# A change to a kernel

A Trainium2 kernel in raw Bass. Each change is traced through the code before it is run; then its result is given, and at the end why.

## The inputs

From the reference program:

~~~python
D_MODEL = 1024
BATCH = 1
SEQ = 512
DEPTH = 2
DEC_BATCH = 8
DEC_SEQ = 1
PAST_LEN = 4096
PAGE_SIZE = 128
MLA_HEADS = 8
Q_RANK = 384
KV_RANK = 256
NOPE_DIM = 64
ROPE_DIM = 32
V_DIM = 64
MLA_WIDTH = MLA_HEADS * V_DIM
ROPE_THETA = 10000.0
Q_BLOCK = 128
GMLP_GROUPS = 8
GMLP_CHUNK = 128
GMLP_WIDTH = 512
GMLP_GDIM = GMLP_WIDTH // GMLP_GROUPS
GLA_HEADS = 4
GLA_DK = 64
GLA_DV = 128
GLA_KW = GLA_HEADS * GLA_DK
GLA_VW = GLA_HEADS * GLA_DV
GLA_GATE_RANK = 16
GLA_TAU = 16.0
GLA_CHUNK = 64
N_BRANCH = 3
D_FF = ((8 * D_MODEL // 3 + 255) // 256) * 256
IN_SPLITS = (Q_RANK, KV_RANK, ROPE_DIM, GMLP_WIDTH, GMLP_WIDTH, GLA_KW, GLA_KW, GLA_VW,
             GLA_GATE_RANK, GLA_VW, N_BRANCH * D_MODEL)
D_IN = sum(IN_SPLITS)
kernel_name = 'hybrid_mla_gmlp_gla_decoder_step'
~~~

The reference program's inputs, by name, type and shape:

~~~text
x_prompt: float32 [1, 512, 1024]
x_sample: float32 [8, 1, 1024]
cache_ckv: float32 [2, 320, 128, 256]
cache_krope: float32 [2, 320, 128, 32]
state_gla: float32 [2, 8, 4, 64, 128]
page_table: int32 [8, 32]
g_mix: float32 [2, 1024]
w_in: float32 [2, 1024, 6320]
g_q: float32 [2, 384]
w_uq: float32 [2, 384, 8, 96]
g_kv: float32 [2, 256]
w_uk: float32 [2, 256, 8, 64]
w_uv: float32 [2, 256, 8, 64]
g_v: float32 [2, 512]
b_v: float32 [2, 512]
w_s: float32 [2, 8, 128, 128]
b_s: float32 [2, 8, 128]
w_a2: float32 [2, 16, 256]
b_a: float32 [2, 256]
g_gla: float32 [2, 128]
w_pa: float32 [2, 512, 1024]
w_pb: float32 [2, 512, 1024]
w_pc: float32 [2, 512, 1024]
w_o: float32 [2, 1024, 1024]
g_ffn: float32 [2, 1024]
w_gu: float32 [2, 1024, 5632]
w_down: float32 [2, 2816, 1024]
g_final: float32 [1024]
~~~

## The kernel

This version passes the check below. Parts that the changes do not touch are left out, as marked.

~~~python
import numpy as np
from contextlib import ExitStack
import concourse.bass as bass
from concourse import mybir
F32, F32R, BF16, I32 = mybir.dt.float32, mybir.dt.float32r, mybir.dt.bfloat16, mybir.dt.int32
ALU, ACT, AX = mybir.AluOpType, mybir.ActivationFunctionType, mybir.AxisListType
D, TP, TS, DEPTH, DEC = 1024, 512, 8, 2, 8
T, HT = TP + TS, (TP + TS) // 2
KD = D // 128
PAGE, NPG = 128, 32
H, QR, KVR, NOPE, ROPE = 8, 384, 256, 64, 32
GW, GH, GV = 512, 4, 128
# ... lines 13 to 21 left out
G_MIX, G_Q, G_KV, G_V, B_V, B_A, G_GLA, G_FFN, G_FIN = 0, 8, 11, 13, 17, 21, 23, 24, 32
# ... lines 23 to 79 left out
    def mark(self, key, event=None, by=1):
        sem = self.sem(key)
        self.count[key] += by
        self.last = (key, self.count[key])
        if event is not None:
            assert event not in self.at, event
            self.at[event] = self.last
        return sem, by
    def upto(self, event, turn=None):
        key, value = self.known[event] if self.known else ("x_loaded", 16)
        if turn is not None and self.known:
            value = turn * self.known["total " + key] + value
        return self.sem(key), value
    def own(self):
        key, value = self.last or ("x_loaded", 0)
        return self.sem(key), value
def plan():
    groups, slabs = ["n1"], []
    def lin(*names):
        for n in names:
            groups.append(n)
            slabs.append((n, n))
# ... lines 102 to 116 left out
    for j in range(4):
        if j < 3:
            qk(j + 1)
        for h in (2 * j, 2 * j + 1):
            groups.extend([f"pt{h}a", f"pt{h}b"])
        for h in (2 * j, 2 * j + 1):
            groups.append(f"o{h}")
            if j < 3:
                groups.extend([f"s{h + 2}a", f"s{h + 2}b"])
    groups.extend(["ql", "qr"])
    for g in range(2):
        groups.extend([f"S{g}n", f"pt{g}n", f"O{g}n"])
        for c in range(9):
            now, last = c < 8, c > 0
            groups.extend([f"rt{g}{c}", f"ct{g}{c}0", f"ct{g}{c}1"] if now else [])
            groups.extend([f"pt{g}{c - 1}"] if last else [])
            groups.extend([f"S{g}{c}", f"ct{g}{c}2", f"ct{g}{c}3"] if now else [])
            groups.extend([f"O{g}{c - 1}"] if last else [])
        groups.extend([f"Ot{g}", f"oh{g}"])
    lin(*[f"v{i}" for i in range(4)], *[f"u{i}" for i in range(4)])
    groups.extend(["wsT", "bm", "bv", "vt01", "vt23", "vs"] + [f"mx{i}" for i in range(4)])
# ... lines 138 to 147 stand in the diff
    lin("wo0", "wo1")
    groups.append("n2")
    lin(*[f"wo{m}" for m in range(2, 8)])
    for f in range(KF):
        lin(f"gt{f}", f"up{f}")
    for m in range(8):
        groups.append(f"dn{m}")
        slabs.extend((f"dn{m}{i}", f"dn{m}") for i in range(3))
    return groups, slabs
def places(groups):
    at, before, held, turn = {}, {}, {}, 0
    for g in groups:
# ... lines 160 to 171 left out
        else:
            banks = [2 * turn, 2 * turn + 1]
            turn = (turn + 1) % 4
        at[g] = banks[0]
        before[g] = sorted({held[b] for b in banks if b in held}, key=groups.index)
# ... lines 177 to 195 left out
def trunk(nc, a, known):
    groups, slabs = plan()
    first_bank, before = places(groups)
    si = {n: i for i, (n, _) in enumerate(slabs)}
    stack = ExitStack()
    with stack:
        S = Signals(nc, stack, known)
        mark, upto, own = S.mark, S.upto, S.own
        cursor = [(nc.sbuf_base + 31) // 32 * 32]
        top = [0]
        def sb(name, shape, dt=F32):
            size = int(np.prod(shape[1:])) * mybir.dt.size(dt)
            t = nc.alloc_sbuf_tensor_at(name, shape, dt, offset=cursor[0])
            cursor[0] += (size + 31) // 32 * 32
            top[0] = max(top[0], cursor[0])
            return t
        xT = sb("xT", [128, KD, T])
        hh, hl = sb("hh", [128, KD, T], F32R), sb("hl", [128, KD, T], F32R)
# ... lines 214 to 218 left out
        var, rs0, rs = sb("var", [128, T]), sb("rs0", [128, T]), sb("rs", [128, T])
# ... lines 220 to 226 left out
        gn = sb("gn", [128, 40])
# ... lines 228 to 264 left out
        cursor[0] = attn
# ... lines 266 to 275 left out
        cursor[0] -= 2048
# ... lines 277 to 282 left out
        cursor[0] = after_a
        brh[1], brl[1] = sb("hbh", [128, 4, T], F32R), sb("hbl", [128, 4, T], F32R)
        after_b = cursor[0]
# ... lines 286 to 288 left out
        vtok = sb("vtok", [128, 4, 512])
        tri = sb("tri", [128, 128])
        vso = sb("vso", [8, 512])
# ... lines 292 to 303 stand in the diff
        cursor[0] += 2080 - 1536
        bB = sb("bB", [128, TP])
        efs, ebl = sb("efs", [128, TS]), sb("ebl", [128, 4])
# ... lines 307 to 309 left out
        cursor[0] -= 8192
        Vsel = sb("Vsel", [8, 2, DEC, 128])
        AT, atmp = sb("AT", [128, 2, 4, 128]), sb("atmp", [128, 2, 4, 128])
        cursor[0] -= 4096
# ... lines 314 to 318 left out
        ee, qe, ke = [ee, rs0[:, 0:TP]], [qe, var[:, 0:TP]], [ke, rs[:, 0:TP]]
        cursor[0] = after_c
# ... lines 321 to 323 left out
        cursor[0] = fixed
        fh, fl = sb("fh", [128, KF, T], F32R), sb("fl", [128, KF, T], F32R)
        fsig = [sb(f"fsig{i}", [128, T]) for i in range(2)]
        cursor[0] = fixed
# ... lines 328 to 330 left out
        def bank(g, b=0):
            return PS[:, first_bank[g] + b, :]
        def pair(g, n=HT):
            s = first_bank[g]
            return PS[:, s:s + 2, 0:n]
        def halves(ap):
            return ap.rearrange("p (a b) -> p a b", a=2)
# ... lines 338 to 412 left out
        def _(dve):
            S.last = None
            split = [0]
            def weights(i):
                while split[0] <= min(i + AHEAD, len(slabs) - 1):
                    k = split[0]
                    name = slabs[k][0]
                    dve.wait_ge(*upto(f"whi {k}"))
                    lo = split_views(name, wl[k % W_RING], raw[k % RAW_RING])
                    hi = split_views(name, wh[k % W_RING], raw[k % RAW_RING])
                    for n, ((dl, r), (dh, _)) in enumerate(zip(lo, hi)):
                        dve.wait_ge(*own())
                        ins = dve.tensor_tensor(dl, r, dh.bitcast(F32), ALU.subtract)
                        if n == len(lo) - 1:
                            ins.then_inc(*mark("w_low_ready", f"wlo {k}"))
                    split[0] += 1
# ... lines 429 to 435 left out
            def rsqrt(c, width, eps):
                dve.wait_ge(*upto(f"pe {c}"))
                dve.wait_ge(*own())
                dve.tensor_scalar(halves(var[:, :]), pair(c), 1.0 / width, eps, ALU.mult, ALU.add).then_inc(*mark("var_ready", f"free {c}"))
                dve.wait_ge(*upto(f"rs0 {c}"))
                dve.wait_ge(*own())
                dve.tensor_tensor(rs[:, :], rs0[:, :], rs0[:, :], ALU.mult).then_inc(*mark("dve_step"))
                dve.wait_ge(*own())
                dve.wait_ge(*own())
                dve.scalar_tensor_tensor(rs[:, :], rs[:, :], -0.5, var[:, :], ALU.mult, ALU.mult).then_inc(*mark("dve_step"))
                dve.wait_ge(*own())
                dve.wait_ge(*own())
                dve.scalar_tensor_tensor(rs[:, :], rs[:, :], 1.5, rs0[:, :], ALU.add, ALU.mult).then_inc(*mark("dve_step"))
# ... lines 449 to 453 left out
            def normed(n, src, gain, dh, dl, prefix, place=None):
                pend = []
                for k in range(n):
                    y = place(k) if place else ynext()[:, :]
                    dve.wait_ge(*own())
                    dve.scalar_tensor_tensor(y, src(k), gn[:, gain + k:gain + k + 1], rs[:, :], ALU.mult, ALU.mult).then_inc(*mark("value_ready", f"y {prefix}{k}"))
# ... lines 460 to 494 left out
            with dve.Fori(0, DEPTH) as l:
# ... lines 496 to 508 left out
                dve.tensor_tensor(halves(krt[:, :]), pair("krA"), halves(rotk[:, 0, :]), ALU.mult).then_inc(*mark("dve_evac", "free krA"))
# ... lines 510 to 512 left out
                dve.tensor_tensor(halves(krot[:, :]), pair("krB"), halves(rotk[:, 1, :]), ALU.mult).then_inc(*mark("dve_evac", "free krB"))
# ... lines 514 to 516 left out
                dve.tensor_tensor(krot[:, :], krt[:, :], krot[:, :], ALU.add).then_inc(*mark("value_ready", "krot"))
# ... lines 518 to 534 left out
                def qk(j):
                    weights(si[f"q{j}"])
                    for e in range(2):
# ... lines 538 to 541 left out
                        dve.tensor_tensor(halves(y[:, :]), pair(f"q{h}"), halves(rot[:, e, :]), ALU.mult).then_inc(*mark("value_ready", f"y q{h}"))
# ... lines 543 to 549 left out
                def maxima(h):
# ... lines 551 to 562 left out
                    dve.tensor_reduce(mx[e][:, 1:2], bank(f"s{h}b")[:, 0:256], AX.X, ALU.max).then_inc(*mark("dve_step"))
                    dve.wait_ge(*own())
                    dve.wait_ge(*own())
                    dve.tensor_scalar(nmx[e][:, :], mx[e][:, :], -SC, None, ALU.mult).then_inc(*mark("value_ready", f"nmx {h}"))
                def normalise(h):
# ... lines 568 to 570 left out
                    dve.reciprocal(rrec[e][:, :], rsum[e][:, :]).then_inc(*mark("dve_step"))
                    dve.wait_ge(*own())
                    for n, i in enumerate((0, 1, 2, 3)):
# ... lines 574 to 577 left out
                        if n == 3:
                            ins.then_inc(*mark("value_ready", f"P {h}"))
# ... lines 580 to 608 left out
                dve.memset(qrz[:, :, :, :], 0.0).then_inc(*mark("dve_step"))
# ... lines 610 to 625 left out
                for g in range(2):
# ... lines 627 to 632 left out
                    dve.tensor_reduce(ms[1][:, :], sn[:, :], AX.X, ALU.max).then_inc(*mark("dve_step"))
                    dve.wait_ge(*own())
                    dve.wait_ge(*own())
                    dve.tensor_scalar(nms[:, 1:2], ms[1][:, :], -SC, None, ALU.mult).then_inc(*mark("value_ready", f"nms {g}n"))
# ... lines 637 to 641 left out
                    dve.tensor_copy(ls[:, 0:1], lc[:, 1:2]).then_inc(*mark("dve_step"))
                    dve.wait_ge(*own())
                    def fold_in(c):
# ... lines 645 to 647 left out
                        dve.scalar_tensor_tensor(ls[:, 0:1], ls[:, 0:1], al[:, e:e + 1], lc[:, e:e + 1], ALU.mult, ALU.add).then_inc(*mark("dve_step"))
# ... lines 649 to 651 left out
                        dve.scalar_tensor_tensor(Oacc[:, :], Oacc[:, :], al[:, e:e + 1], bank(f"O{g}{c}")[:, 0:256],
                                                    ALU.mult, ALU.add).then_inc(*mark("dve_evac", f"free O{g}{c}"))
                        dve.wait_ge(*upto(f"free O{g}{c}"))
                    def new_maximum(c):
# ... lines 656 to 660 left out
                        dve.tensor_reduce(mc[:, 0:1], bank(f"S{g}{c}"), AX.X, ALU.max).then_inc(*mark("dve_step"))
                        dve.wait_ge(*own())
                        dve.tensor_tensor(ms[e][:, :], ms[1 - e][:, :], mc[:, 0:1], ALU.max).then_inc(*mark("dve_step"))
                        dve.wait_ge(*own())
                        dve.tensor_scalar(nms[:, e:e + 1], ms[e][:, :], -SC, None, ALU.mult).then_inc(*mark("value_ready", f"nms {g}{c}"))
# ... lines 666 to 676 left out
                    dve.reciprocal(ls[:, 1:2], ls[:, 0:1]).then_inc(*mark("dve_step"))
                    dve.wait_ge(*own())
                    dve.wait_ge(*own())
                    dve.tensor_scalar(Oacc[:, :], Oacc[:, :], ls[:, 1:2], None, ALU.mult).then_inc(*mark("value_ready", f"O {g}"))
# ... lines 681 to 702 left out
                for i in range(4):
# ... lines 704 to 706 left out
                    ins.then_inc(*mark("value_ready", f"vc {i}" if i < 3 else "free bm"))
# ... lines 708 to 712 left out
                ins.then_inc(*mark("dve_step"))
# ... lines 714 to 717 left out
                ins.then_inc(*mark("value_ready", "vn"))
# ... lines 719 to 724 left out
                for i in range(4):
                    y = ynext()
                    dve.wait_ge(*own())
                    dve.tensor_scalar(y[:, TP:T], vf[:, i, TP:T], w00[:, i:i + 1], bsb[:, i, 0:1], ALU.mult, ALU.add).then_inc(*mark("dve_step"))
# ... lines 729 to 736 left out
                    dve.tensor_tensor(y[:, :], y[:, :], uf[:, i, :], ALU.mult).then_inc(*mark("value_ready", f"y hb{i}"))
# ... lines 738 to 745 left out
                for p in range(2):
                    dve.wait_ge(*upto(f"pe a{p}"))
                    dve.wait_ge(*own())
                    dve.tensor_scalar(halves(bA[:, :]), pair(f"a{p}"), gn[:, B_A + p:B_A + p + 1], 0.0, ALU.add, ALU.min).then_inc(*mark("value_ready", f"zmin {p}"))
# ... lines 750 to 752 left out
                    dve.tensor_tensor(bA[:, :], bA[:, :], rs0[:, :], ALU.subtract).then_inc(*mark("dve_step"))
                    dve.wait_ge(*own())
                    dve.wait_ge(*own())
                    dve.tensor_scalar(bA[:, :], bA[:, :], 1.0 / 16.0, None, ALU.mult).then_inc(*mark("dve_step"))
                    dve.wait_ge(*own())
                    dve.wait_ge(*own())
                    dve.tensor_copy(efs[:, :], bA[:, TP:T]).then_inc(*mark("value_ready", f"lf {p}"))
                    cur, nxt = bA, bB
                    d = 1
                    while d < 128:
# ... lines 763 to 765 left out
                        dve.tensor_copy(nv[:, :, 0:d], cv[:, :, 0:d])
                        dve.wait_ge(*own())
                        dve.tensor_tensor(nv[:, :, d:128], cv[:, :, d:128], cv[:, :, 0:128 - d], ALU.add).then_inc(*mark("dve_step"))
                        dve.wait_ge(*own())
# ... lines 770 to 778 stand in the diff
                    dve.wait_ge(*upto(f"act gq{p}"))
                    dve.wait_ge(*upto(f"act gk{p}"))
                    def masked_in(n):
                        dve.wait_ge(*upto(f"pe A{p}{n}"))
                        m = lev[:, n, :].unsqueeze(1).broadcast_to([128, 4, 128])
                        for e in range(2):
# ... lines 785 to 787 left out
                            ins = dve.tensor_tensor(dst[:, e, :, :], src, m, ALU.mult)
                        ins.then_inc(*mark("dve_evac", f"free A{p}{n}"))
                        if n:
                            dve.wait_ge(*upto(f"free A{p}{n}"))
                            dve.wait_ge(*own())
                            dve.tensor_tensor(AT[:, :, :, :], AT[:, :, :, :], atmp[:, :, :, :], ALU.add).then_inc(*mark("value_ready", f"AT {p}{n}"))
                            dve.wait_ge(*own())
                    def exponents(n):
# ... lines 796 to 804 left out
                        dve.tensor_tensor(dv[:, :, 1, :], bv[:, :, 1, :], ref, ALU.subtract).then_inc(*mark("value_ready", f"D {p}{n}"))
                    exponents(0)
                    for n in range(7):
# ... lines 808 to 811 left out
                        dve.tensor_tensor(qe[n % 2][:, :], gq[:, 0:TP], ee[n % 2][:, :], ALU.mult)
                        dve.wait_ge(*own())
                        dve.tensor_tensor(ke[n % 2][:, :], gk[:, 0:TP], ee[n % 2][:, :], ALU.mult).then_inc(*mark("value_ready", f"qk {p}{n}"))
                        if n < 6:
                            exponents(n + 1)
                        if n:
# ... lines 818 to 823 stand in the diff
                                      bv[:, :, 127:128].broadcast_to([128, 4, 128]), bv, ALU.subtract)
                    dve.wait_ge(*own())
                    dve.tensor_copy(ebl[:, :], bv[:, :, 127]).then_inc(*mark("dve_step"))
                    dve.wait_ge(*own())
                    dve.wait_ge(*own())
                    dve.tensor_copy(qb[:, :], b[:, 0:TP]).then_inc(*mark("value_ready", f"Dend {p}"))
                    dve.wait_ge(*upto(f"Eend {p}"))
                    dve.wait_ge(*own())
                    dve.tensor_tensor(qb[:, :], gq[:, 0:TP], qb[:, :], ALU.mult)
                    dve.wait_ge(*own())
                    dve.tensor_tensor(ke[0][:, :], gk[:, 0:TP], ee[0][:, :], ALU.mult).then_inc(*mark("value_ready", f"kb {p}"))
                    evac(f"Kt{p}", kbt[:, :, :].rearrange("p a b -> p (a b)"), bank(f"Kt{p}"))
                    if p:
                        dve.wait_ge(*upto(f"out Sall {p - 1}"))
                    dve.wait_ge(*own())
                    dve.memset(Sall[:, 0, :], 0.0).then_inc(*mark("dve_step"))
                    dve.wait_ge(*own())
                    dve.wait_ge(*upto(f"pe U{p}"))
                    for c in range(4):
                        dve.wait_ge(*own())
                        ins = dve.scalar_tensor_tensor(Sall[:, c + 1, :], Sall[:, c, :], ebl[:, c:c + 1],
                                                       bank(f"U{p}")[:, 128 * c:128 * c + 128], ALU.mult, ALU.add)
                        if c < 3:
# ... lines 847 to 852 stand in the diff
                    dve.wait_ge(*upto(f"free Ks{p}"))
                    dve.wait_ge(*upto(f"pe Kt{p}"))
                    for e in range(2):
                        dve.wait_ge(*own())
                        ins = dve.tensor_tensor(Vsel[:, e, :, :],
                                                kvs[:, 1 + e, :].unsqueeze(1).broadcast_to([8, 8, 128]),
                                                ident[0:8, 0:8].unsqueeze(2).broadcast_to([8, 8, 128]), ALU.mult)
                    ins.then_inc(*mark("value_ready", f"Vsel {p}"))
                    dve.wait_ge(*upto(f"S0 {p}"))
                    dve.wait_ge(*upto(f"pe Us{p}"))
                    if p:
                        dve.wait_ge(*upto(f"out S1 {p - 1}"))
                    for q in range(8):
                        dve.wait_ge(*own())
                        ins = dve.scalar_tensor_tensor(S1[:, q, :], S0[:, q, :], efs[:, q:q + 1],
# ... lines 868 to 881 stand in the diff
                for m in range(8):
                    y = ynext()
                    for j in range(3):
# ... lines 885 to 890 left out
                        dve.tensor_tensor(halves(dst[:, :]), pair(f"P{j}{m}"), halves(gsig[(3 * m + j) % 2][:, :]), ALU.mult).then_inc(*mark("dve_evac", f"free P{j}{m}"))
                        dve.wait_ge(*upto(f"free P{j}{m}"))
                        if j:
                            dve.wait_ge(*own())
                            dve.tensor_tensor(y[:, :], y[:, :], gtmp[:, :], ALU.add).then_inc(*mark("value_ready", f"y mix{m}" if j == 2 else None))
# ... lines 896 to 900 left out
                for m in range(8):
# ... lines 902 to 904 left out
                    dve.tensor_tensor(halves(xT[:, m, :]), pair(f"wo{m}"), halves(xT[:, m, :]), ALU.add).then_inc(*mark("dve_evac", f"free wo{m}"))
# ... lines 906 to 909 left out
                for f in range(KF):
# ... lines 911 to 916 left out
                    dve.tensor_tensor(halves(y[:, :]), pair(f"up{f}"), halves(fsig[f % 2][:, :]), ALU.mult).then_inc(*mark("value_ready", f"y ff{f}"))
# ... lines 918 to 921 left out
                for m in range(8):
# ... lines 923 to 926 left out
                    dve.tensor_tensor(halves(xT[:, m, :]), pair(f"dn{m}"), halves(xT[:, m, :]), ALU.add).then_inc(*mark("dve_evac", f"free dn{m}"))
# ... lines 928 to 935 left out
            dve.tensor_scalar(halves(var[:, :]), PS[:, 0:2, 0:HT], 1.0 / D, 1e-6, ALU.mult, ALU.add).then_inc(*mark("end_var"))
# ... lines 937 to 945 left out
            for k in range(8):
                dve.wait_ge(*own())
                dve.scalar_tensor_tensor(xT[:, k, :], xT[:, k, :], gn[:, G_FIN + k:G_FIN + k + 1], rs[:, :],
                                         ALU.mult, ALU.mult).then_inc(S.sem("end_y"), 1)
# ... lines 950 to 957 left out
        def _(act):
# ... lines 959 to 964 left out
            def weights(i):
                while split[0] <= min(i + AHEAD, len(slabs) - 1):
                    k = split[0]
                    act.wait_ge(*upto(f"raw {k}"))
                    if k >= W_RING:
                        wait_slab_used(act, "act", k - W_RING)
                    views = split_views(slabs[k][0], wh[k % W_RING], raw[k % RAW_RING])
                    for n, (d, r) in enumerate(views):
                        act.wait_ge(*own())
                        ins = act.activation(d, r, ACT.Copy)
                        if n == len(views) - 1:
                            ins.then_inc(*mark("w_high_ready", f"whi {k}"))
                    split[0] += 1
                    load(k + RAW_RING - 1, l)
            nsq = [0]
            def square(src, halved=False):
                i = nsq[0]
                if i >= 2:
                    act.wait_ge(*upto(f"sq used {i - 2}"))
                act.wait_ge(*own())
                act.activation(halves(sq[i % 2][:, :]) if halved else sq[i % 2][:, :], src, ACT.Square).then_inc(*mark("square_ready", f"sq {i}"))
                nsq[0] += 1
            def hi(name, pieces, after):
                for e in after:
                    act.wait_ge(*upto(e))
                for n, (dst, src) in enumerate(pieces):
                    act.wait_ge(*own())
                    ins = act.activation(dst, src, ACT.Copy)
                    if n == len(pieces) - 1:
                        ins.then_inc(*mark("high_ready", f"hi {name}"))
# ... lines 995 to 1004 stand in the diff
                return yr[(ycount[0] - 1) % 2]
            def hi_normed(n, dh, prefix, place=None):
                for k in range(n):
# ... lines 1008 to 1012 left out
            with act.Fori(0, DEPTH) as l:
                load(RAW_RING - 1, l)
                for k in range(8):
                    square(xT[:, k, :])
                weights(-1)
                rs_guess("n1")
                hi_normed(8, hh, "h")
                def low_rank(n, dst):
                    weights(si[n])
                    act.wait_ge(*upto(f"pe {n}"))
                    square(pair(n), halved=True)
                    act.wait_ge(*own())
                    act.activation(halves(dst), pair(n), ACT.Copy).then_inc(*mark("act_evac", f"free {n}"))
# ... lines 1026 to 1049 left out
                def exps(h):
# ... lines 1051 to 1061 left out
                    ins.then_inc(*mark("act_evac", f"exp {h}"))
# ... lines 1063 to 1083 left out
                for g in range(2):
                    act.wait_ge(*upto(f"nms {g}n"))
                    act.wait_ge(*own())
                    act.activation(ps[1][:, 0:8], sn[:, :], ACT.Exp, bias=nms[:, 1:2], scale=SC, accum_out=lc[:, 1:2]).then_inc(*mark("act_evac", f"exps {g}n"))
                    def pack_keys(c):
# ... lines 1089 to 1093 left out
                        act.activation(krc[:, :, :].rearrange("p b (q r) -> p b q r", q=4),
                                       pages[(8 * g + c) % 3][:, :, :, KVR:KVR + ROPE], ACT.Copy).then_inc(*mark("keys_packed", f"krc {g}{c}"))
                    pack_keys(0)
                    for c in range(9):
                        if c:
# ... lines 1099 to 1106 left out
                            act.activation(ps[e][:, :], bank(f"S{g}{c - 1}"), ACT.Exp, bias=nms[:, e:e + 1], scale=SC,
                                           accum_out=lc[:, e:e + 1]).then_inc(*mark("act_evac", f"exps {g}{c - 1}"))
                        if c < 8:
# ... lines 1110 to 1113 left out
                            act.activation(ckT[0][:, :, :], pair(f"ct{g}{c}0", 512), ACT.Copy).then_inc(*mark("act_evac", f"free ct{g}{c}0"))
                        if c:
# ... lines 1116 to 1121 left out
                            act.activation(pT[:, :, :].rearrange("p a b -> p (a b)"), bank(f"pt{g}{c - 1}"), ACT.Copy).then_inc(*mark("act_evac", f"free pt{g}{c - 1}"))
                        if c < 8:
# ... lines 1124 to 1126 left out
                            act.activation(ckT[0][:, :, :], pair(f"ct{g}{c}2", 512), ACT.Copy).then_inc(*mark("act_evac", f"free ct{g}{c}2"))
# ... lines 1128 to 1130 left out
                for i in range(4):
# ... lines 1132 to 1137 left out
                    act.activation(halves(vf[:, i, :]), pair(f"v{i}"), ACT.Copy).then_inc(*mark("act_evac", f"free v{i}"))
                S.at["act vf"] = S.at["free v3"]
                for i in range(4):
# ... lines 1141 to 1143 left out
                    act.activation(halves(uf[:, i, :]), pair(f"u{i}"), ACT.Copy).then_inc(*mark("act_evac", f"free u{i}"))
                S.at["act uf"] = S.at["free u3"]
                for i in range(4):
                    act.wait_ge(*upto(f"vc {i}" if i < 3 else "free bm"))
                    square(vf[:, i, :])
                rs_guess("bv")
                for i in range(4):
# ... lines 1151 to 1156 stand in the diff
                    act.activation(halves(rs0[:, :]), pair(f"a{p}"), ACT.Abs, bias=gn[:, B_A + p:B_A + p + 1]).then_inc(*mark("act_step"))
                    act.wait_ge(*own())
                    S.at[f"free a{p}"] = ("act_step", S.count["act_step"])
                    act.wait_ge(*own())
                    act.activation(rs0[:, :], rs0[:, :], ACT.Exp, scale=-1.0).then_inc(*mark("act_step"))
                    act.wait_ge(*own())
                    act.wait_ge(*own())
                    act.activation(rs0[:, :], rs0[:, :], ACT.Ln, bias=one1[:, :]).then_inc(*mark("act_evac", f"softplus {p}"))
                    weights(si[f"gq{p}"])
                    act.wait_ge(*upto(f"pe gq{p}"))
# ... lines 1167 to 1169 left out
                        act.wait_ge(*upto("y hc01"))
                    act.wait_ge(*own())
                    act.activation(halves(gq[:, :]), pair(f"gq{p}"), ACT.Copy, scale=0.125).then_inc(*mark("act_evac", f"free gq{p}"))
                    weights(si[f"gk{p}"])
# ... lines 1174 to 1189 stand in the diff
                        if n >= 2:
                            act.wait_ge(*upto(f"qk {p}{n - 2}"))
                        act.wait_ge(*own())
                        act.activation(ee[n % 2][:, :], dd[:, :], ACT.Exp).then_inc(*mark("act_evac", f"E {p}{n}"))
                    act.wait_ge(*upto(f"Dend {p}"))
                    act.wait_ge(*own())
                    act.activation(efs[:, :], efs[:, :], ACT.Exp)
                    act.wait_ge(*own())
                    act.activation(ebl[:, :], ebl[:, :], ACT.Exp)
                    act.wait_ge(*own())
# ... lines 1200 to 1219 stand in the diff
                        hi(f"hc{p}{e}", [(brh[2][:, 2 * p + e, :], y[:, :])], [f"y hc{p}{e}"])
                prev = None
                for m in range(8):
                    y = ynext()
                    for j in range(3):
# ... lines 1225 to 1232 left out
                        act.activation(halves(gsig[n % 2][:, :]), pair(f"g{j}{m}"), ACT.Sigmoid).then_inc(*mark("act_evac", f"sig {j}{m}"))
# ... lines 1234 to 1248 left out
                for f in range(KF):
# ... lines 1250 to 1254 left out
                    act.activation(halves(fsig[f % 2][:, :]), pair(f"gt{f}"), ACT.Silu).then_inc(*mark("act_evac", f"silu {f}"))
# ... lines 1256 to 1277 left out
            act.activation(rs0[:, :], var[:, :], ACT.Ln).then_inc(S.sem("end_ln"), 1)
            act.wait_ge(S.sem("end_ln"), 1)
            act.wait_ge(*own())
            act.activation(rs0[:, :], rs0[:, :], ACT.Exp, scale=-0.5).then_inc(S.sem("end_rs0"), 1)
        @block.tensor
        def _(pe):
# ... lines 1284 to 1294 left out
            def linear(g, parts, xh, xl, c0=0, full=T, ready=None):
                begin(g)
                total = sum(nk_of(n) for n in parts)
                k0 = 0
                for n in parts:
                    pe.wait_ge(*upto(f"wlo {si[n]}"))
                    for k in range(nk_of(n)):
                        if ready:
                            pe.wait_ge(*upto(f"{ready}{k0}"))
                        w = [slab(n, True)[:, k, c0:c0 + 128], slab(n, False)[:, k, c0:c0 + 128]]
                        if full == T:
                            for b in range(2):
                                c = slice(HT * b, HT * b + HT)
                                ins = passes(bank(g, b)[:, 0:HT], w, [xh[:, k0, c], xl[:, k0, c]], k0, k0 == 0, k0 == total - 1)
                        else:
                            ins = passes(bank(g)[:, 0:full], w, [xh[:, k0, 0:full], xl[:, k0, 0:full]], k0, k0 == 0, k0 == total - 1)
                        k0 += 1
                    if n != parts[-1]:
                        ins.then_inc(*mark("slab_read", f"read {n}"))
                ins.then_inc(*mark("group_ready", f"pe {g}"))
# ... lines 1315 to 1330 left out
            def turn(out, in_):
                n = in_.shape[0]
                return pe.transpose(out, in_, ident[0:n, 0:n])
# ... lines 1334 to 1336 left out
            for k in range(8):
# ... lines 1338 to 1342 left out
                turn(PS[:, s + 1, 0:TS], xs[:, 128 * k:128 * k + 128]).then_inc(*mark("x_group", f"pe x{k}"))
# ... lines 1344 to 1346 left out
            with pe.Fori(0, DEPTH) as l:
# ... lines 1348 to 1386 left out
                turn(bank("smpT")[0:8, 256:384], krot[:, TP:T]).then_inc(*mark("group_ready", "pe smpT"))
# ... lines 1388 to 1461 left out
                for g in range(2):
# ... lines 1463 to 1471 left out
                    turn(bank(f"pt{g}n")[0:8, 0:128], ps[1][:, 0:8]).then_inc(*mark("group_ready", f"pe pt{g}n"))
# ... lines 1473 to 1574 left out
                for i in range(4):
                    ins = turn(bank("vs")[0:8, 128 * i:128 * i + 128], vf[:, i, TP:T])
# ... lines 1577 to 1588 left out
                linear("ga", ["ga"], hh, hl)
                for p in range(2):
                    begin(f"a{p}")
                    pe.wait_ge(*upto("free ga"))
                    pe.wait_ge(*upto("ld wa2"))
                    for b in range(2):
# ... lines 1595 to 1608 stand in the diff
                        begin(f"A{p}{n}")
                        pe.wait_ge(*upto(f"qk {p}{n}" if n < 7 else f"free gk{p}"))
                        for c in range(4):
                            t = slice(128 * c, 128 * c + 128)
                            for e in range(2):
# ... lines 1614 to 1619 stand in the diff
                        ins = turn(bank(f"Kt{p}")[:, 128 * c:128 * c + 128], ke[0][:, 128 * c:128 * c + 128])
                    ins.then_inc(*mark("group_ready", f"pe Kt{p}"))
                    begin(f"U{p}")
                    pe.wait_ge(*upto(f"free Kt{p}"))
                    pe.wait_ge(*upto(f"free Vt{p}"))
                    for e in range(2):
                        r = slice(64 * e, 64 * e + 64)
# ... lines 1627 to 1632 stand in the diff
                    for e in range(2):
                        r = slice(64 * e, 64 * e + 64)
                        for c in range(4):
                            t = slice(128 * c, 128 * c + 128)
                            ins = pe.matmul(bank(f"oc{p}", e)[:, t], Vt[:, c, e, :], AT[:, e, c, :], start=True, stop=c == 0)
                            if c:
                                ins = pe.matmul(bank(f"oc{p}", e)[:, t], Sall[r, c, :], qb[r, t], start=False, stop=True)
                    ins.then_inc(*mark("group_ready", f"pe oc{p}"))
# ... lines 1641 to 1648 stand in the diff
                        r = slice(64 * e, 64 * e + 64)
                        for b in range(2):
                            ins = pe.matmul(bank(f"Us{p}", b)[r, :], kvs[:, 0, r],
                                            Vsel[:, e, 4 * b:4 * b + 4, :].rearrange("p a b -> p (a b)"), start=True, stop=True)
                    ins.then_inc(*mark("group_ready", f"pe Us{p}"))
                    begin(f"os{p}")
                    pe.wait_ge(*upto(f"free Us{p}"))
                    for e in range(2):
                        r = slice(64 * e, 64 * e + 64)
                        for q in range(8):
                            ins = pe.matmul(bank(f"os{p}", e)[:, q:q + 1], S1[r, q, :], gq[r, TP + q:TP + q + 1], start=True, stop=True)
                    ins.then_inc(*mark("group_ready", f"pe os{p}"))
                    sums(f"no{p}0", 1)
                    sums(f"no{p}1", 1)
                for m in range(8):
                    for j in range(3):
                        linear(f"g{j}{m}", [f"g{j}{m}"], hh, hl)
                        pe.wait_ge(*upto({0: "lo ysm", 1: "lo hb3", 2: "lo hc11"}[j]))
                        linear(f"P{j}{m}", [f"P{j}{m}"], brh[j], brl[j])
# ... lines 1668 to 1690 left out
            for k in range(8):
# ... lines 1692 to 1697 left out
                turn(PS[0:8, s + 1, 0:128], xT[:, k, TP:T]).then_inc(S.sem("end_turned"), 1)
        @block.sync
        def _(sp):
# ... lines 1701 to 1709 left out
            with sp.Fori(0, DEPTH) as l:
                sp.dma_start(gn[:, :], a["gains"][bass.ds(l, 1), :, :].rearrange("a p c -> p (a c)")).then_inc(*mark("gains_loaded", "ld gains", 16))
# ... lines 1712 to 1750 left out
                for p in range(2):
                    sp.wait_ge(*upto(f"AT {p}7"))
                    sp.dma_start(S0[:, :, :], a["state_gla"][bass.ds(l, 1), :, 2 * p:2 * p + 2, :, :].rearrange("a b h k v -> (a h k) b v")).then_inc(*mark("s0_loaded", f"S0 {p}", 16))
                    sp.wait_ge(*upto(f"free U{p}"))
                    sp.dma_start(a["new_gla_prompt"][bass.ds(l, 1), 0, 2 * p:2 * p + 2, :, :].rearrange("a h k v -> (a h k) v"), Sall[:, 4, :]).then_inc(*mark("gla_stored", f"out Sall {p}", 16))
                    sp.wait_ge(*upto(f"out Sall {p}"))
                    sp.wait_ge(*upto(f"free Us{p}"))
# ... lines 1758 to 1826 left out
~~~

## The check

Each version is built for the chip and then run in the instruction-level simulator with its race detector on. The run must end, and the outputs must be finite and agree with the reference within bounds. A version can fail by a data race, a semaphore race, a deadlock, NaN or inf, wrong values, a read of memory that it has not written, or a refusal by the build. The simulator fills memory that was never written with NaN and refuses most reads of bytes that still belong to an earlier tile.

## Change 1, to the kernel above

~~~diff
--- before.py
+++ after.py
@@ -138,10 +138,14 @@
     lin("ga")
     for p in range(2):
         groups.append(f"a{p}")
-        lin(f"gq{p}", f"gk{p}", f"gv{p}0", f"gv{p}1", f"gg{p}0", f"gg{p}1")
+        lin(f"gq{p}", f"gk{p}", *(("gv00", "gv01", "gg00", "gg01") if p == 0 else ("gg11",)))
         groups.append(f"Vt{p}")
         groups.extend(f"A{p}{n}" for n in range(8))
-        groups.extend([f"Kt{p}", f"U{p}", f"oc{p}", f"Ks{p}", f"Us{p}", f"os{p}", f"no{p}0", f"no{p}1"])
+        for step, filler in ((("Kt", "U"), "gv10"), (("oc", "Ks"), "gv11"), (("Us", "os"), "gg10")):
+            if p == 0:
+                lin(filler)
+            groups.extend(f"{n}{p}" for n in step)
+        groups.extend([f"no{p}0", f"no{p}1"])
     for m in range(8):
         for j in range(3):
             lin(f"g{j}{m}", f"P{j}{m}")
@@ -292,12 +296,18 @@
         cursor[0] = after_b
         brh[2], brl[2] = sb("hch", [128, 4, T], F32R), sb("hcl", [128, 4, T], F32R)
         after_c = cursor[0]
+        cursor[0] = after_b + 4160
+        gv1 = sb("gv1", [128, 2, T])
+        cursor[0] += 4160
+        sg1 = sb("sg1", [128, 2, T])
+        cursor[0] = after_c
         ga, wa2 = sb("ga", [16, T]), sb("wa2", [16, 256])
         gq, gk = sb("gq", [128, T]), sb("gk", [128, T])
         gv = sb("gv", [128, 2, T])
         cursor[0] -= 4160
         of = sb("of", [128, 2, T])
         sg = sb("sg", [128, 2, T])
+        gvs, ofs, sgs = [gv, gv1], [of, gv1], [sg, sg1]
         bA = sb("bA", [128, T])
         cursor[0] -= 2080
         kvs = sb("kvs", [8, 3, 128])
@@ -770,9 +780,8 @@
                         cur, nxt = nxt, cur
                         d *= 2
                     b = cur
-                    for n in ("gq", "gk", "gv", "gg"):
-                        for s in ("",) if n in ("gq", "gk") else ("0", "1"):
-                            weights(si[f"{n}{p}{s}"])
+                    for n in ("gq0", "gk0", "gv00", "gv01", "gg00", "gg01") if p == 0 else ("gk1", "gg11"):
+                        weights(si[n])
                     dve.wait_ge(*upto(f"pe Vt{p}"))
                     dve.wait_ge(*own())
                     dve.tensor_copy(Vt[:, :, :, :].rearrange("p (a c) v w -> p a (c v w)", a=2), pair(f"Vt{p}", 512)).then_inc(*mark("dve_evac", f"free Vt{p}"))
@@ -818,6 +827,8 @@
                             masked_in(n - 1)
                     masked_in(6)
                     masked_in(7)
+                    if p == 0:
+                        weights(si["gv10"])
                     bv = b[:, 0:TP].rearrange("p (c t) -> p c t", c=4)
                     dve.wait_ge(*own())
                     dve.tensor_tensor(dd[:, :].rearrange("p (c t) -> p c t", c=4),
@@ -847,6 +858,8 @@
                             ins.then_inc(*mark("dve_step"))
                             dve.wait_ge(*own())
                     ins.then_inc(*mark("dve_evac", f"free U{p}"))
+                    if p == 0:
+                        weights(si["gv11"])
                     dve.wait_ge(*upto(f"pe Ks{p}"))
                     dve.wait_ge(*own())
                     dve.tensor_copy(kvs[:, :, :].rearrange("p a b -> p (a b)"), bank(f"Ks{p}")[0:8, 0:384]).then_inc(*mark("dve_evac", f"free Ks{p}"))
@@ -868,14 +881,17 @@
                                                        bank(f"Us{p}", q // 4)[:, 128 * (q % 4):128 * (q % 4) + 128],
                                                        ALU.mult, ALU.add)
                     ins.then_inc(*mark("dve_evac", f"free Us{p}"))
+                    if p == 0:
+                        weights(si["gg10"])
+                        weights(si["gq1"])
                     for e in range(2):
                         rsqrt(f"no{p}{e}", GV, 1e-6)
                         y = ynext()
                         dve.wait_ge(*own())
-                        dve.scalar_tensor_tensor(y[:, :], of[:, e, :], gn[:, G_GLA:G_GLA + 1], rs[:, :], ALU.mult, ALU.mult).then_inc(*mark("dve_step"))
-                        dve.wait_ge(*own())
-                        dve.wait_ge(*own())
-                        dve.tensor_tensor(y[:, :], y[:, :], sg[:, e, :], ALU.mult).then_inc(*mark("value_ready", f"y hc{p}{e}"))
+                        dve.scalar_tensor_tensor(y[:, :], ofs[p][:, e, :], gn[:, G_GLA:G_GLA + 1], rs[:, :], ALU.mult, ALU.mult).then_inc(*mark("dve_step"))
+                        dve.wait_ge(*own())
+                        dve.wait_ge(*own())
+                        dve.tensor_tensor(y[:, :], y[:, :], sgs[p][:, e, :], ALU.mult).then_inc(*mark("value_ready", f"y hc{p}{e}"))
                         k = 2 * p + e
                         lo(f"hc{p}{e}", [(brl[2][:, k, :], y[:, :], brh[2][:, k, :])])
                 prev = None
@@ -995,10 +1011,7 @@
             def rs_guess(c):
                 act.wait_ge(*upto(f"free {c}"))
                 act.wait_ge(*own())
-                act.activation(rs0[:, :], var[:, :], ACT.Ln).then_inc(*mark("act_step"))
-                act.wait_ge(*own())
-                act.wait_ge(*own())
-                act.activation(rs0[:, :], rs0[:, :], ACT.Exp, scale=-0.5).then_inc(*mark("rs0_ready", f"rs0 {c}"))
+                act.activation(rs0[:, :], var[:, :], ACT.Abs_reciprocal_sqrt).then_inc(*mark("rs0_ready", f"rs0 {c}"))
             ycount = [0]
             def ynext():
                 ycount[0] += 1
@@ -1151,6 +1164,16 @@
                     y = ynext()
                     hi(f"hb{i}", [(brh[1][:, i, :], y[:, :])], [f"y hb{i}"])
                 weights(si["ga"])
+                def values(p, e):
+                    weights(si[f"gv{p}{e}"])
+                    act.wait_ge(*upto(f"pe gv{p}{e}"))
+                    act.wait_ge(*own())
+                    act.activation(halves(gvs[p][:, e, :]), pair(f"gv{p}{e}"), ACT.Copy).then_inc(*mark("act_evac", f"free gv{p}{e}"))
+                def gates(p, e):
+                    weights(si[f"gg{p}{e}"])
+                    act.wait_ge(*upto(f"pe gg{p}{e}"))
+                    act.wait_ge(*own())
+                    act.activation(halves(sgs[p][:, e, :]), pair(f"gg{p}{e}"), ACT.Silu).then_inc(*mark("act_evac", f"free gg{p}{e}"))
                 for p in range(2):
                     act.wait_ge(*upto(f"zmin {p}"))
                     act.wait_ge(*own())
@@ -1174,16 +1197,13 @@
                     act.wait_ge(*upto(f"pe gk{p}"))
                     act.wait_ge(*own())
                     act.activation(halves(gk[:, :]), pair(f"gk{p}"), ACT.Copy).then_inc(*mark("act_evac", f"free gk{p}"))
-                    for e in range(2):
-                        weights(si[f"gv{p}{e}"])
-                        act.wait_ge(*upto(f"pe gv{p}{e}"))
-                        act.wait_ge(*own())
-                        act.activation(halves(gv[:, e, :]), pair(f"gv{p}{e}"), ACT.Copy).then_inc(*mark("act_evac", f"free gv{p}{e}"))
-                    for e in range(2):
-                        weights(si[f"gg{p}{e}"])
-                        act.wait_ge(*upto(f"pe gg{p}{e}"))
-                        act.wait_ge(*own())
-                        act.activation(halves(sg[:, e, :]), pair(f"gg{p}{e}"), ACT.Silu).then_inc(*mark("act_evac", f"free gg{p}{e}"))
+                    if p == 0:
+                        for e in range(2):
+                            values(0, e)
+                        for e in range(2):
+                            gates(0, e)
+                    else:
+                        gates(1, 1)
                     S.at[f"act gq{p}"], S.at[f"act gk{p}"] = S.at[f"free gq{p}"], S.at[f"free gk{p}"]
                     for n in range(7):
                         act.wait_ge(*upto(f"D {p}{n}"))
@@ -1200,20 +1220,27 @@
                     act.activation(qb[:, :], qb[:, :], ACT.Exp)
                     act.wait_ge(*own())
                     act.activation(ee[0][:, :], dd[:, :], ACT.Exp).then_inc(*mark("act_evac", f"Eend {p}"))
+                    if p == 0:
+                        values(1, 0)
+                        values(1, 1)
                     act.wait_ge(*upto(f"pe oc{p}"))
                     act.wait_ge(*upto(f"pe Ks{p}"))
                     for e in range(2):
                         act.wait_ge(*own())
-                        ins = act.activation(of[:, e, 0:TP], bank(f"oc{p}", e), ACT.Copy)
+                        ins = act.activation(ofs[p][:, e, 0:TP], bank(f"oc{p}", e), ACT.Copy)
                     ins.then_inc(*mark("act_evac", f"free oc{p}"))
+                    if p == 0:
+                        gates(1, 0)
                     act.wait_ge(*upto(f"pe os{p}"))
                     for e in range(2):
                         act.wait_ge(*own())
-                        ins = act.activation(of[:, e, TP:T], bank(f"os{p}", e)[:, 0:8], ACT.Copy)
+                        ins = act.activation(ofs[p][:, e, TP:T], bank(f"os{p}", e)[:, 0:8], ACT.Copy)
                     ins.then_inc(*mark("act_evac", f"free os{p}"))
                     act.wait_ge(*upto(f"free os{p}"))
                     for e in range(2):
-                        square(of[:, e, :])
+                        square(ofs[p][:, e, :])
+                    if p == 0:
+                        weights(si["gq1"])
                     for e in range(2):
                         rs_guess(f"no{p}{e}")
                         y = ynext()
@@ -1595,14 +1622,14 @@
                         ins = pe.matmul(bank(f"a{p}", b)[:, 0:HT], wa2[:, 128 * p:128 * p + 128], ga[:, HT * b:HT * b + HT],
                                         start=True, stop=True)
                     ins.then_inc(*mark("group_ready", f"pe a{p}"))
-                    for n in (f"gq{p}", f"gk{p}", f"gv{p}0", f"gv{p}1", f"gg{p}0", f"gg{p}1"):
+                    for n in ("gq0", "gk0", "gv00", "gv01", "gg00", "gg01") if p == 0 else ("gq1", "gk1", "gg11"):
                         linear(n, [n], hh, hl)
                     begin(f"Vt{p}")
                     pe.wait_ge(*upto(f"free gv{p}1"))
                     for c in range(4):
                         for e in range(2):
                             ins = turn(bank(f"Vt{p}", c // 2)[:, 256 * (c % 2) + 128 * e:256 * (c % 2) + 128 * e + 128],
-                                       gv[:, e, 128 * c:128 * c + 128])
+                                       gvs[p][:, e, 128 * c:128 * c + 128])
                     ins.then_inc(*mark("group_ready", f"pe Vt{p}"))
                     for n in range(8):
                         q, k = (qe[n % 2], ke[n % 2]) if n < 7 else (gq, gk)
@@ -1614,6 +1641,8 @@
                                 r = slice(64 * e, 64 * e + 64)
                                 ins = pe.matmul(bank(f"A{p}{n}", e)[:, t], k[r, t], q[r, t], start=True, stop=True)
                         ins.then_inc(*mark("group_ready", f"pe A{p}{n}"))
+                    if p == 0:
+                        linear("gv10", ["gv10"], hh, hl)
                     begin(f"Kt{p}")
                     pe.wait_ge(*upto(f"kb {p}"))
                     for c in range(4):
@@ -1627,6 +1656,8 @@
                         for c in range(4):
                             ins = pe.matmul(bank(f"U{p}")[r, 128 * c:128 * c + 128], kbt[:, c, r], Vt[:, c, e, :], start=True, stop=True)
                     ins.then_inc(*mark("group_ready", f"pe U{p}"))
+                    if p == 0:
+                        linear("gv11", ["gv11"], hh, hl)
                     begin(f"oc{p}")
                     pe.wait_ge(*upto(f"free U{p}"))
                     pe.wait_ge(*upto(f"AT {p}7"))
@@ -1641,8 +1672,10 @@
                     begin(f"Ks{p}")
                     turn(bank(f"Ks{p}")[0:8, 0:128], gk[:, TP:T])
                     for e in range(2):
-                        ins = turn(bank(f"Ks{p}")[0:8, 128 + 128 * e:256 + 128 * e], gv[:, e, TP:T])
+                        ins = turn(bank(f"Ks{p}")[0:8, 128 + 128 * e:256 + 128 * e], gvs[p][:, e, TP:T])
                     ins.then_inc(*mark("group_ready", f"pe Ks{p}"))
+                    if p == 0:
+                        linear("gg10", ["gg10"], hh, hl)
                     begin(f"Us{p}")
                     pe.wait_ge(*upto(f"Vsel {p}"))
                     for e in range(2):
~~~

### Trace

1. The hunks in order.
- Plan: reorders groups and slabs; pair 1's `gv10`, `gv11`, `gg10` move among pair 0's steps.
- Allocation: `gv1` at `after_b + 4160`, `sg1` at `after_b + 12480`, and the lists `gvs`, `ofs`, `sgs`.
- VectorE weights list: six names for p = 0, `gk1` and `gg11` for p = 1.
- VectorE: `weights(si["gv10"])` after `masked_in(7)`.
- VectorE: `weights(si["gv11"])` after `free U0`.
- VectorE: `weights` of `gg10` and `gq1` after `free Us0`; the normalisation reads `ofs[p]`, `sgs[p]`.
- ScalarE: `rs_guess` becomes one `Abs_reciprocal_sqrt`.
- ScalarE: helpers `values` and `gates`; the old loops become p = 0 calls plus `gates(1, 1)`; pair 1's other calls are spread after `Eend 0`, after `free oc0`, and `weights(si["gq1"])` after the squares.
- TensorE: the linear list, `Vt` and `Ks` sources, and three inserted linears.

2. Allocation in bytes. A `[128, 4, T]` fp32 tensor takes 4 × 520 × 4 = 8320 bytes, so `hch` is 0 to 8320 past `after_b` and `hcl` 8320 to 16640. `gv1` takes 4160 to 8320, which is `hch[:, 2:4]`. The next `cursor[0] += 4160` gives 12480, so `sg1` is 12480 to 16640, which is `hcl[:, 2:4]`. Nothing extends past `after_c`, so the space does not grow.

3. Does pair 0 write over these overlays? It writes `brh[2][:, k, :]` and `brl[2][:, k, :]` with k = 0, 1, bytes 0 to 4160 and 8320 to 12480. In pair 1, `hi hc10` writes `hch[:, 2]`, that is `gv1[:, 0]`, only after `y hc10`, which follows the last reader of `ofs[1][:, 0]` on VectorE; the squares come earlier on ScalarE. Slice 3 follows `y hc11`. `lo hc1e` comes after `y hc1e` on VectorE itself, which has then read `sg1[:, e]`. The overlay closes for these accesses. The gMLP buffers at `after_b` are allocated on omitted lines; ScalarE has waited for `y hb3` by then, and nothing more can be decided about them.

4. Does `plan` match TensorE's order? For p = 0 the plan gives A00 to A07, `gv10`, Kt0, U0, `gv11`, oc0, Ks0, `gg10`, Us0, os0, no00, no01. TensorE issues A00 to A07, `linear("gv10")`, Kt0, U0, `linear("gv11")`, oc0, Ks0, `linear("gg10")`, Us0, os0, then the sums. For p = 1 both give a1, gq1, gk1, gg11, Vt1. The bank turns follow the same order.

5. Slab order matters next. After pair 0's `gg01` the slabs run gv10, gv11, gg10, gq1, gk1, gg11. Put `gg01` at index s; then gv10 = s+1, gv11 = s+2, gg10 = s+3, gq1 = s+4. Both engines use `while split[0] <= min(i + AHEAD, len(slabs) - 1)`. `AHEAD` is on an omitted line. `weights(-1)` before the first slab primes slabs only if `AHEAD` is at least 1; call it A. Far more than A slabs follow, so the `min` does not clip.

6. VectorE's first new call. After its p = 0 list, ending in `weights(si["gg01"])`, VectorE has split through s + A. After `masked_in(7)` comes `weights(si["gv10"])`, whose last trip is k = s + 1 + A. It opens with `dve.wait_ge(*upto(f"whi {k}"))`, so VectorE stalls until ScalarE has made the high half of slab s + 1 + A.

7. Where does ScalarE make that half? In p = 0 its calls run gq0, gk0, `values(0, 0)`, `values(0, 1)`, `gates(0, 0)`, `gates(0, 1)`; the last is `weights(si["gg01"])`, which stops at s + A. Then comes `for n in range(7)` with `D`, an optional `qk` wait and `Exp`; the printed body holds no `weights`. Then stands `act.wait_ge(*upto(f"Dend {p}"))`, four exponentials, and only then `values(1, 0)`, which calls `weights(si["gv10"])` and marks `whi` for s + 1 + A.

8. Who raises `Dend 0`? Only VectorE, on `dve.tensor_copy(qb[:, :], b[:, 0:TP]).then_inc(*mark("value_ready", f"Dend {p}"))`. That line stands after the new call, past the `dd` subtraction and the `ebl` copy. So VectorE at `whi s+1+A` waits for ScalarE, and ScalarE at `Dend 0` waits for VectorE.

9. Could something else satisfy either wait? With A = 1, the slab is gv11: ScalarE has made gv10 but not gv11. With A = 2 it is gg10, and the pattern is the same for every A, even 0. The `whi` counter is `w_high_ready`, raised only inside ScalarE's `weights`; `Dend` uses `value_ready`, raised by VectorE in its own program order, and VectorE is blocked at a sequencer wait. The new call is inside `if p == 0`, so it is met in the first layer. TensorE can complete `gv10`, whose low half was made within VectorE's p = 0 list, but raises neither count. The cycle does not depend on timing.

10. Later calls. `weights(si["gv11"])` on VectorE needs s + 2 + A, which ScalarE makes in `values(1, 1)` after `pe gv10`; that would close by itself. `linear("gg10")` precedes Us0 while VectorE's own call for it follows `free Us0`; its low half is made by the end of the gv11 call when A ≥ 1. `weights(si["gq1"])` on ScalarE follows os0, which needs `free Us0`, marked before VectorE's matching call.

11. `rs_guess` now writes `rs0` from `var` in one activation and still marks `rs0 {c}`; the intermediate `act_step` had only its own-engine wait. The Newton lines on VectorE refine the guess. The Trainium skill warns about `Rsqrt` and `Reciprocal` accuracy and does not say how this function behaves; a refusal here is a small remaining chance.

12. Weighing: overlays, banks and later fillers close as printed. The crossing of `whi` for slab gv10 + AHEAD with `Dend 0` is certain on every schedule and comes in the first layer before any output is complete. The forecast is a deadlock between VectorE and ScalarE.

Verdict before the run: it deadlocks (chance of passing: 4 in 100).

### Result

The version deadlocked.

~~~text
DeadlockException: Deadlock detected!
simulate(): machine quiescent with 13 timeline(s) still parked — deadlock:
  Core 0: DVE waits for ACT, ACT waits for DVE.
  The program has branches, so an instruction said to be still to come may never run.
  Core 0: DVE is stuck at I-1743 (EventSemaphore, just before kernel.py:435): w_high_ready (Sem107) is 33 and must be >= 34. ACT I-3092 (Activation, kernel.py:990) adds 1 on each pass of its loop, and ACT is stuck in that loop at I-4278; 160 more instructions would add to it.
  Core 0: ACT is stuck at I-4278 (EventSemaphore, just before kernel.py:1216): value_ready (Sem113) is 90 and must be >= 91. DVE I-280 (TensorScalarPtr, kernel.py:469) adds 1 on each pass of its loop, and DVE is stuck in that loop at I-1743; 168 more instructions would add to it.
  Core 0: SP is stuck at I-20743 (FusedRegOps, just before kernel.py:1788): dve_evac (Sem118) is 107 and must be >= 109. DVE I-357 (TensorTensor, kernel.py:519) adds 1 on each pass of its loop, and DVE is stuck in that loop at I-1743; 163 more instructions would add to it.
  Core 0: PE is stuck at I-9780 (Matmult, kernel.py:1360): value_ready (Sem113) is 90 and must be >= 92. DVE I-280 (TensorS
~~~

## Trying a fix

Step 8 found this cycle. DVE's `w_high_ready` at 33 of 34 is the `whi` wait in `weights(si["gv10"])`; ACT's `value_ready` at 90 of 91 is `Dend 0`. VectorE's call must follow `Dend 0`. After `kb 0`, it also holds back neither `Eend 0` nor `Kt0`.

~~~diff
--- before.py
+++ after.py
@@ -828,20 +828,20 @@
                     masked_in(6)
                     masked_in(7)
+                    bv = b[:, 0:TP].rearrange("p (c t) -> p c t", c=4)
+                    dve.wait_ge(*own())
+                    dve.tensor_tensor(dd[:, :].rearrange("p (c t) -> p c t", c=4),
+                                      bv[:, :, 127:128].broadcast_to([128, 4, 128]), bv, ALU.subtract)
+                    dve.wait_ge(*own())
+                    dve.tensor_copy(ebl[:, :], bv[:, :, 127]).then_inc(*mark("dve_step"))
+                    dve.wait_ge(*own())
+                    dve.wait_ge(*own())
+                    dve.tensor_copy(qb[:, :], b[:, 0:TP]).then_inc(*mark("value_ready", f"Dend {p}"))
+                    dve.wait_ge(*upto(f"Eend {p}"))
+                    dve.wait_ge(*own())
+                    dve.tensor_tensor(qb[:, :], gq[:, 0:TP], qb[:, :], ALU.mult)
+                    dve.wait_ge(*own())
+                    dve.tensor_tensor(ke[0][:, :], gk[:, 0:TP], ee[0][:, :], ALU.mult).then_inc(*mark("value_ready", f"kb {p}"))
                     if p == 0:
                         weights(si["gv10"])
-                    bv = b[:, 0:TP].rearrange("p (c t) -> p c t", c=4)
-                    dve.wait_ge(*own())
-                    dve.tensor_tensor(dd[:, :].rearrange("p (c t) -> p c t", c=4),
-                                      bv[:, :, 127:128].broadcast_to([128, 4, 128]), bv, ALU.subtract)
-                    dve.wait_ge(*own())
-                    dve.tensor_copy(ebl[:, :], bv[:, :, 127]).then_inc(*mark("dve_step"))
-                    dve.wait_ge(*own())
-                    dve.wait_ge(*own())
-                    dve.tensor_copy(qb[:, :], b[:, 0:TP]).then_inc(*mark("value_ready", f"Dend {p}"))
-                    dve.wait_ge(*upto(f"Eend {p}"))
-                    dve.wait_ge(*own())
-                    dve.tensor_tensor(qb[:, :], gq[:, 0:TP], qb[:, :], ALU.mult)
-                    dve.wait_ge(*own())
-                    dve.tensor_tensor(ke[0][:, :], gk[:, 0:TP], ee[0][:, :], ALU.mult).then_inc(*mark("value_ready", f"kb {p}"))
                     evac(f"Kt{p}", kbt[:, :, :].rearrange("p a b -> p (a b)"), bank(f"Kt{p}"))
                     if p:
~~~

VectorE now raises `Dend 0` and `kb 0` before it needs the next high half, which ScalarE makes after `Eend 0` without waiting for `Kt0`. Low halves still precede `linear("gv11")`, and the `gv11`, `gg10` and `gq1` calls keep matching order. No space or count changes. The remaining risks, likely small, are left-out ring waits, a race on the overlays of `gv1` and `sg1`, and the accuracy of `Abs_reciprocal_sqrt`, all hidden until now. Chance of passing: 82 in 100.

The patched version passed the check.

The run confirms that the cycle is gone and that the later fillers, the overlays of `gv1` and `sg1` and the new `rs_guess` pass together in the simulator; none was tested alone, and the patched version was not run on a chip. The patch cures the fault and keeps all three fillers. It gives up splitting the low half before `Dend 0`, and the copy out of `Kt0` still follows that split, as it did in the version that deadlocked.

## Why change 1 failed

The deciding rule comes from the code: each engine takes its waits in program order, so a signal that stands behind a wait cannot help to satisfy that wait. Before the change, VectorE called `weights` for pair 0 only ahead of the `A` steps, with the same last slab as ScalarE's calls, so no `whi` wait stood between `masked_in(7)` and `Dend 0`.

A chip running this order would hang too: the Trainium skill's page on debugging hangs lists an unsatisfiable set of semaphore waits as a cause (not run).

The trace in hindsight. The forecast was right, and steps 6 to 9 decided it.

The slab order in step 5 recounts correctly: `lin(filler)` three times, for gv10, gv11 and gg10, then gq1, gk1, gg11.

Steps 5 to 7 left `AHEAD` open; step 9 rightly shows that its value does not matter. Step 3 rested partly on left-out allocation lines, and step 11 left the accuracy of `Abs_reciprocal_sqrt` open. The patched version leaves both the overlay and that activation in place, so its pass settles both doubts for the simulator. It also bears out step 10 on the later calls.

To carry over. When a change adds a look-ahead call on one engine that waits for another engine's matching call, compare the positions of the two calls against every signal passed between those engines, and confirm that every signal the partner waits for ahead of its matching call can be raised without passing the new wait.
